# A change to a kernel

A Trainium2 kernel in Tile. Each change is traced through the code before it is run; then its result is given, and at the end why.

## The inputs

From the reference program:

~~~python
D_MODEL = 1024
BATCH = 1
SEQ = 512
DEPTH = 1
N_META = 16
POOL_WIDTH = D_MODEL // 2
POOL_WINDOWS = (2, 4, 8, 16)
POOL_GROUP = POOL_WIDTH // len(POOL_WINDOWS)
N_HEADS = 8
HEAD_DIM = 64
ATTN_WIDTH = N_HEADS * HEAD_DIM
Q_BLOCK = 128
RMS_EPS = 1e-6
IN_SIZES = (POOL_WIDTH, POOL_WIDTH, ATTN_WIDTH, ATTN_WIDTH, ATTN_WIDTH, ATTN_WIDTH, N_HEADS, D_MODEL, D_MODEL)
N_IN = 2 * POOL_WIDTH + 4 * ATTN_WIDTH + N_HEADS + 2 * D_MODEL
CHUNK = 64
TOKEN_BLOCK = 128
EPS = 1e-6
SB_HEADS = 8
SB_HEAD_DIM = 64
SB_WIDTH = SB_HEADS * SB_HEAD_DIM
MLA_HEADS = 8
MLA_NOPE_DIM = 64
MLA_ROPE_DIM = 32
MLA_QK_DIM = MLA_NOPE_DIM + MLA_ROPE_DIM
MLA_V_DIM = 64
MLA_Q_RANK = 384
MLA_KV_RANK = 256
MLA_WIDTH = MLA_HEADS * MLA_V_DIM
ROPE_THETA = 10000.0
MIX_WIDTH = SB_WIDTH + MLA_WIDTH
IN_SPLITS = (SB_WIDTH, 2 * SB_WIDTH, 3 * SB_WIDTH,
             3 * SB_WIDTH + MLA_Q_RANK,
             3 * SB_WIDTH + MLA_Q_RANK + MLA_KV_RANK)
PEER_HEADS = 8
PEER_N_KEYS = 128
def setup_inputs(seed=0):
    out = dict(first_inputs(seed))
    for name, value in second_inputs(seed + 1).items():
        if name != "x":
            out[name + "_2"] = value
    return out
def setup_inputs(seed=0):
    import zlib
    import numpy as np
    out = dict(_drawn_inputs(seed))
    spreads = {}
    factors = {'norm_g': 5.179,
     'attn_norm_2': 2.85,
     'cq_norm_2': 5.763,
     'ckv_norm_2': 3.749,
     'q_norm_2': 5.486,
     'k_norm_2': 6.265,
     'sb_out_norm_2': 5.436,
     'mla_out_norm_2': 5.411,
     'ffn_norm_2': 8.0,
     'peer_w_q_2': 5.318,
     'peer_sub_keys_2': 5.292,
     'peer_u_2': 5.856,
     'peer_v_2': 5.298}
    for name, (base, spread) in spreads.items():
        noise = np.random.default_rng([zlib.crc32(name.encode()), seed]).standard_normal(out[name].shape)
        drawn = base * np.exp(spread * noise) if base else spread * noise
        out[name] = __import__('jax').numpy.asarray(drawn.astype(out[name].dtype))
    for name, factor in factors.items():
        out[name] = (out[name] * factor).astype(out[name].dtype)
    return out
~~~

## The kernel

This version passes the check below. Parts that the changes do not touch are left out, as marked.

~~~python
import math
from contextlib import ExitStack
import numpy as np
import concourse.bass as bass
import concourse.tile as tile
from concourse import mybir
from concourse._compat import with_exitstack
F32 = mybir.dt.float32
F32R = mybir.dt.float32r
BF16 = mybir.dt.bfloat16
I32 = mybir.dt.int32
F16 = mybir.dt.float16
# ... lines 13 to 16 left out
PSUM = bass.MemoryType.PSUM
T = 512
TT = 4
D = 1024
KD = 8
NM = 16
H = 8
# ... lines 24 to 27 left out
INV_FREQ = [float(np.float32(1.0) / np.float32(10000.0 ** (j * 2.0 / 32.0))) for j in range(16)]
# ... lines 29 to 39 left out
def run_all(*gens):
    gens = [g for g in gens if g is not None]
    while gens:
        for g in list(gens):
            try:
                next(g)
            except StopIteration:
                gens.remove(g)
def drain(g):
    for _ in g:
        pass
@with_exitstack
def hybrid_mla_peer_kernel(ctx: ExitStack, tc: tile.TileContext, x, meta, gains, rows, bforget, wf, w1v, w1u, poolw,
                           wup, wout, pos, w2v, w2u, wcq, wckv, wuq, wukv, wo, wpq, skT, uT, peer_u, peer_v, out, stop=None):
    nc = tc.nc
# ... lines 55 to 62 stand in the diff
    ctx.enter_context(tc.manual_schedule())
    def bank(tag, bufs):
        return ps.tile([128, 512], F32, name=tag, tag=tag, bufs=bufs)
    def mm_bank():
        return bank("mm", 2)
    ident = glob.tile([128, 128], F32, name="ident")
    gain = glob.tile([128, NGAIN], F32, name="gain")
    mhalf = glob.tile([128, 8], F32, name="mhalf")
    bf_t = glob.tile([8, 1], F32, name="bf_t")
    xres = px.tile([128, TT, D], F32, name="xres", tag="xres")
    pA = ctx.enter_context(tc.tile_pool(name="pA", bufs=1))
    strmB = ctx.enter_context(ExitStack())
    pB = strmB.enter_context(tc.tile_pool(name="pB", bufs=1))
# ... lines 76 to 79 left out
    G.memset(ident, 1.0)
    G.affine_select(ident, ident, pattern=[[1, 128]], compare_op=OP.is_equal, fill=0.0, base=0, channel_multiplier=-1)
    G.memset(mhalf, -0.5)
    identb, mask_c, mask_s, mask_k = [pB.tile([128, 128], BF16, name=n) for n in ("identb", "mask_c", "mask_s", "mask_k")]
    junkb = pB.tile([128, D], BF16, name="junkb")
    stream = []
    for arr, n in ((w1v, 4), (w1u, 16), (wup, 4), (wout, 4), (w2v, 2), (w2u, 4), (wcq, 2), (wckv, 2), (wuq, 2), (wukv, 1),
                   (wo, 4), (wpq, 8)):
        for i in range(n):
            stream.append(arr[i])
# ... lines 90 to 100 left out
    def split_next():
        i = st["split"]
        if i < len(stream):
            r, n = raws.pop(i)
            hi = strm.tile([128, 2048], F32R, name="whi", tag="whi")
            lo = strm.tile([128, 2048], F32R, name="wlo", tag="wlo")
            S.activation(hi[:, :n], r[:, :n], AF.Copy)
# ... lines 108 to 110 left out
    def unit(k, n):
        i = st["use"]
        st["use"] += 1
        while st["split"] <= i:
            split_next()
            load_next()
        hi, lo = splits.pop(i)
        pat = "p (k n) -> p k n"
        return (hi[:, :k * n].rearrange(pat, k=k), lo[:, :k * n].rearrange(pat, k=k))
    def ahead():
        if st["split"] <= st["use"]:
            split_next()
            load_next()
    def mm3(o, L, R, start, stop):
        PE.matmul(o, L[0], R[0], start=start, stop=False)
        PE.matmul(o, L[0], R[1], start=False, stop=False)
        PE.matmul(o, L[1], R[0], start=False, stop=stop)
    def split_evac(hi, lo, src):
        S.activation(hi, src, AF.Copy)
        V.tensor_tensor(lo, src, hi.bitcast(F32), op=OP.subtract)
    def row_of(dst, name, eng=None):
        o, w = ROWS[name]
        (eng or nc.scalar).dma_start(dst, rows[:, o:o + w].to_broadcast([dst.shape[0], w]))
# ... lines 134 to 139 left out
    def col_of(pool, src, n, p=128):
        ss = small.tile([128, 1], F32, name="ss", tag="ss")
        S.activation(junkb[:p, :n], src, AF.Square, accum_out=ss[:p])
        return rstd_from_ss(ss[:p], n, p)
    def sel_of(pair, k, sl):
        return (pair[0][:, k, sl], pair[1][:, k, sl])
    def tok(tt):
        return slice(tt * 128, (tt + 1) * 128)
    def t_tile(u, m, rhs, nk, n=512, o=None):
        o = mm_bank() if o is None else o
        for k in range(nk):
            mm3(o[:, :n], sel_of(u, k, slice(m * 128, (m + 1) * 128)), rhs(k), k == 0, k == nk - 1)
        return o
    def mm_group(o, lhs, u, nk, k0=0, total=None):
        total = nk if total is None else total
        for k in range(nk):
            mm3(o, lhs(k0 + k), (u[0][:, k, :], u[1][:, k, :]), k0 + k == 0, k0 + k == total - 1)
    def tr_tile(src, cols, name="mm", bufs=2):
        b = bank(name, bufs)
        for i, c in enumerate(cols):
            PE.transpose(b[:, tok(i)], src[:, c * 128:(c + 1) * 128], ident)
        return b
    def tail(out_tile, a, b, c, tr, ev, after):
        ahead()
# ... lines 164 to 171 left out
    def weave(main, fill, rate):
        due = 0.0
        for _ in main:
            due += rate
            while due >= 1.0:
                next(fill, None)
                due -= 1.0
        for _ in fill:
            pass
# ... lines 181 to 198 left out
    with ExitStack() as c1:
# ... lines 200 to 287 left out
        V.tensor_tensor(wf2[1], wf_t, wf2[0].bitcast(F32), op=OP.subtract)
# ... lines 289 to 302 left out
        hx = lambda k: (hT[0][:, k, :], hT[1][:, k, :])
# ... lines 304 to 349 left out
        S.activation(fa, fa, AF.Exp, scale=-1.0)
        S.activation(fa, fa, AF.Ln, bias=1.0)
        V.tensor_scalar(fz, fz, -1.0, 0.0, op0=OP.mult, op1=OP.max)
        V.tensor_tensor_scan(C, fz, fa, 0.0, op0=OP.add, op1=OP.add)
# ... lines 354 to 359 left out
        for uu in range(2):
# ... lines 361 to 374 left out
        for uu in range(2):
# ... lines 376 to 384 left out
        def half_tile(u, m, rhs, o, part, nk=8):
            for k in range(part * nk // 2, (part + 1) * nk // 2):
                mm3(o, sel_of(u, k, slice(m * 128, (m + 1) * 128)), rhs(k), k == 0, k == nk - 1)
        def fill1():
# ... lines 389 to 404 left out
            for g in range(4):
# ... lines 406 to 410 left out
                while w < 2 << g:
                    w2 = t1([128, 528], "ws", bufs=2)
# ... lines 413 to 444 left out
        scs, sums = {}, {}
# ... lines 446 to 449 left out
        def meta_scores():
            for par in range(2):
                mi = mm_bank()
                pr = slice(64 * par, 64 * par + 64)
# ... lines 454 to 458 left out
        def att_a(qt, g):
            n = 128 * (qt + 1)
            sc = tB([128, 4, 528], "sc", tag="sc")
            sm = small.tile([128, 4], F32, name="sum1", tag="sum1")
# ... lines 463 to 467 left out
            for hh in range(4):
                h = 4 * g + hh
                pr = slice(64 * (h % 2), 64 * (h % 2) + 64)
# ... lines 471 to 474 left out
                V.tensor_tensor_reduce(sc[:, hh, n0:16 + n], s[:, :w], cb[:, h, n0:16 + n], -1.0,
                                       mnm[:, h:h + 1] if qt == 3 else big, op0=OP.add, op1=OP.min,
                                       accum_out=mn2[:, hh:hh + 1])
                S.activation(sc[:, hh, 0:16 + n], sc[:, hh, 0:16 + n], AF.Exp, scale=-1.0,
                             bias=mn2[:, hh:hh + 1], accum_out=sm[:, hh:hh + 1])
                yield
        def att_b(qt, g):
            n = 128 * (qt + 1)
            sc, sm = scs.pop((qt, g)), sums.pop((qt, g))
# ... lines 484 to 492 left out
            av = bank("av", 1)
            for hh in range(4):
                pt = bank("pt", 2)
                for j in range(qt + 1):
                    PE.transpose(pt[:, tok(j)], sc[:, hh, 16 + j * 128:16 + (j + 1) * 128], ident)
                pts = t1([128, 512], "pts", bufs=2)
# ... lines 499 to 506 left out
            zs = zz[:, qt, g * 256:(g + 1) * 256].rearrange("p (h d) -> p h d", h=4)
# ... lines 508 to 510 left out
        def attention1():
            steps = [(qt, g) for qt in range(4) for g in range(2)]
            prev = None
            for s in steps + [None]:
# ... lines 515 to 517 left out
                while done < 2:
                    done = 0
                    for gg in (ga, gb):
                        try:
                            next(gg)
# ... lines 523 to 526 left out
        weave(attention1(), fill1(), 0.45)
# ... lines 528 to 533 left out
        for uu in range(4):
            u = unit(8, 256)
            for m in range(2):
                o = t_tile(u, m, hx, 8)
                if m == 0:
                    ahead()
                S.activation(ga_t[:, 2 * uu + m, :], o, AF.Tanh, scale=0.5)
            c = uu
            b = bank("s" if c % 2 else "pt", 2)
            for tt in range(TT):
                PE.transpose(b[:, tok(tt)], zz[:, tt, c * 128:(c + 1) * 128], ident)
# ... lines 545 to 551 left out
        for uu in range(4):
            u = unit(8, 256)
            up = (u[0][:, 0:4, :], u[1][:, 0:4, :])
            ua = (u[0][:, 4:8, :], u[1][:, 4:8, :])
            for m in range(2):
                d = 2 * uu + m
                o2 = t_tile(ua, m, yax, 4, o=bank("pt", 2))
                o = t_tile(up, m, ypx, 4, o=bank("s", 2))
                if m == 0:
                    ahead()
                m1 = t1([128, 512], "th", bufs=2)
                m2 = t1([128, 512], "pts", bufs=2)
# ... lines 564 to 566 left out
                S.activation(mg[0][:, d, :], m1, AF.Copy, scale=0.5)
                V.scalar_tensor_tensor(mg[1][:, d, :], m1, 0.5, mg[0][:, d, :].bitcast(F32), op0=OP.mult, op1=OP.subtract)
        for tt in range(TT):
            nc.scalar.dma_start(xres[:, tt, :], x[tok(tt), :])
        h2 = (tA([128, 8, T], "h2_hi", F32R, tag="qk"), tA([128, 8, T], "h2_lo", F32R, tag="vz"))
        xs = tA([128, TT, D], "xs", tag="cb")
        sv = tB([128, 4, T], "sv", tag="ut")
        rr = glob.tile([128, TT, 2], F32, name="rr")
        ssq = {tt: small.tile([128, 2, 2], F32, name="ssq", tag="ssq") for tt in range(TT)}
        def add_half(tt, n, a):
            d = xres[:, tt, n * 512:(n + 1) * 512]
            V.tensor_tensor(d, d, a, op=OP.add)
            S.activation(junkb[:, :512], d, AF.Square, accum_out=ssq[tt][:, n, 0:1])
            V.tensor_tensor(d, d, frow[:, n * 512:(n + 1) * 512], op=OP.mult)
            S.activation(junkb[:, :512], d, AF.Square, accum_out=ssq[tt][:, n, 1:2])
        uv2 = []
        def last1(one, acc):
# ... lines 584 to 592 left out
            def c_(tt):
                for n in range(2):
                    sl = slice(n * 512, (n + 1) * 512)
                    V.scalar_tensor_tensor(xs[:, tt, sl], xres[:, tt, sl], rr[:, tt, 1:2], n2row[:, sl],
                                           op0=OP.mult, op1=OP.mult)
            def tr_(tt):
                names = (("mm", 2), ("mm", 2)) if tt % 2 == 0 else (("av", 1), ("mi", 1))
                bks[tt] = [tr_tile(xs[:, tt, :], range(4 * kk, 4 * kk + 4), *names[kk]) for kk in range(2)]
            def ev_(tt):
                for kk in range(2):
                    sl = (slice(None), slice(4 * kk, 4 * kk + 4), tok(tt))
                    split_evac(h2[0][sl], h2[1][sl], bks[tt][kk].rearrange("p (k t) -> p k t", k=4))
            vacc = []
            def after(tt):
                if tt == 0:
                    uv2.append(unit(4, 512))
                vacc.append(bank("s" if tt % 2 else "pt", 2))
                mm_group(vacc[tt][:, :], lambda k: sel_of(h2, k, tok(tt)), uv2[0], 4, 0, 8)
                if tt == 1:
                    ahead()
                if tt < 3:
                    return
                u = unit(4, 512)
                for t in range(TT):
                    mm_group(vacc[t][:, :], lambda k: sel_of(h2, k, tok(t)), u, 4, 4, 8)
                    if t == 0:
                        ahead()
                    S.copy(sv[:, t, :], vacc[t])
            tail(one, lambda tt: add_half(tt, 1, acc[tt]), b_, c_, tr_, ev_, after)
        for _ in tok_proj(lambda k, sl: sel_of(mg, k, sl), lambda tt, a: add_half(tt, 0, a), last1):
            pass
        for tt in range(TT):
            S.activation(xres[:, tt, :], xres[:, tt, :], AF.Copy, scale=rr[:, tt, 0:1])
    if stop == 1:
        for tt in range(TT):
            nc.sync.dma_start(out[tok(tt), :], xres[:, tt, :])
        return
    with ExitStack() as c2:
        p2 = c2.enter_context(tc.tile_pool(name="p2", bufs=1))
        def t2(shape, name, dt=F32, tag=None, bufs=None):
            return p2.tile(shape, dt, name=name, tag=tag or name, bufs=bufs)
# ... lines 634 to 647 stand in the diff
        row_of(mrow, "qk")
        crow = t2([128, 640], "crow")
        row_of(crow, "ckv")
        posf = t2([128, TT], "posf")
        V.tensor_copy(posf, posi)
# ... lines 653 to 659 stand in the diff
        cs = t2([128, 2, TT, 16], "cs")
        rn = t2([128, TT, 16], "rn")
        C1, C2 = 6.28125, 0.0019350051879882812
        C3 = 2.0 * math.pi - C1 - C2
        MAGIC = 12582912.0
        for w in range(2):
            d = cs[:, w]
            V.tensor_scalar(rn, ang, 1.0 / (2.0 * math.pi), 0.25 if w == 0 else 0.0, op0=OP.mult, op1=OP.add)
            V.tensor_scalar(rn, rn, MAGIC, MAGIC, op0=OP.add, op1=OP.subtract)
            V.scalar_tensor_tensor(d, rn, -C1, ang, op0=OP.mult, op1=OP.add)
            V.scalar_tensor_tensor(d, rn, -C2, d, op0=OP.mult, op1=OP.add)
            V.scalar_tensor_tensor(d, rn, -C3, d, op0=OP.mult, op1=OP.add)
            if w == 0:
                V.tensor_scalar(d, d, math.pi / 2.0, None, op0=OP.add)
            V.tensor_scalar(d, d, 3.1415925, -3.1415925, op0=OP.min, op1=OP.max)
# ... lines 675 to 681 stand in the diff
        ck2 = t2([128, 2, 2, T], "ck2", F32R, tag="ck")
        krot = t2([128, TT, 32], "krot")
        sspe = t2([128, TT], "sspe")
        mqk = {}
        def rope_ops(dst, src, tt, heads):
            c = cs[:, 0, tt, :].unsqueeze(1).to_broadcast([128, heads, 16])
            s = cs[:, 1, tt, :].unsqueeze(1).to_broadcast([128, heads, 16])
            ra = t2([128, 8, 16], "ra", bufs=2)[:, :heads]
            rb = t2([128, 8, 16], "rb", bufs=2)[:, :heads]
            a, b = src[:, :, 0:16], src[:, :, 16:32]
            G.tensor_tensor(ra, a, c, op=OP.mult)
            G.tensor_tensor(rb, b, s, op=OP.mult)
            ra2 = t2([128, 8, 16], "ra", bufs=2)[:, :heads]
            rb2 = t2([128, 8, 16], "rb", bufs=2)[:, :heads]
            G.tensor_tensor(ra2, a, s, op=OP.mult)
            G.tensor_tensor(rb2, b, c, op=OP.mult)
            G.tensor_tensor(dst[:, :, 0:16], ra, rb, op=OP.subtract)
            G.tensor_tensor(dst[:, :, 16:32], ra2, rb2, op=OP.add)
        def prep():
            cn = {}
            lat = lambda tt: (lambda k: sel_of(h2, k, tok(tt)))
            def cq_tile(us, tt):
                o = mm_bank()
                mm_group(o[:, :384], lat(tt), us[0], 4, 0, 8)
                if tt == 3:
                    ahead()
                yield
                mm_group(o[:, :384], lat(tt), us[1], 4, 4, 8)
# ... lines 710 to 715 left out
            def ck_tile(us, tt):
                o = mm_bank()
                mm_group(o[:, :288], lat(tt), us[0], 4, 0, 8)
                if tt == 3:
                    ahead()
                yield
                mm_group(o[:, :288], lat(tt), us[1], 4, 4, 8)
                S.activation(junkb[:, :32], o[:, 256:288], AF.Square, accum_out=sspe[:, tt:tt + 1])
# ... lines 724 to 730 left out
            def c_T(which, dst, tt):
                src = cn.pop((which, tt))
                nk = src.shape[1] // 128
                b = tr_tile(src, range(nk))
                split_evac(dst[:, 0, :, tok(tt)], dst[:, 1, :, tok(tt)], b[:, :nk * 128].rearrange("p (k t) -> p k t", k=nk))
                yield
            def uq_half(us, tt, n):
# ... lines 738 to 740 left out
                o = mm_bank()
                mm_group(o[:, :384], lambda k: (cq2[:, 0, k, tok(tt)], cq2[:, 1, k, tok(tt)]), us[n], 3)
# ... lines 743 to 750 left out
            def q_norm(tt):
                q = cn["qn", tt]
                ss8 = small.tile([128, 8], F32, name="ss8", tag="ss8")
                V.tensor_reduce(ss8, cn.pop(("ss", tt)), axis=AX.X, op=OP.add)
# ... lines 755 to 759 left out
            def uk_half(u, tt, n):
# ... lines 761 to 763 left out
                o = mm_bank()
                for k in range(2):
                    mm3(o, (ck2[:, 0, k, tok(tt)], ck2[:, 1, k, tok(tt)]), sel_of(u, k, slice(n * 512, (n + 1) * 512)),
# ... lines 767 to 772 left out
                V.tensor_copy(mv[:, tt, n * 256:(n + 1) * 256].rearrange("p (h d) -> p h d", h=4), ov[:, :, 64:128])
# ... lines 774 to 776 left out
            def k_norm(tt):
                kn = cn["kn", tt]
                ss8 = small.tile([128, 8], F32, name="ss8", tag="ss8")
                V.tensor_reduce(ss8, cn.pop(("ss", tt))[:, :, 0:64], axis=AX.X, op=OP.add)
# ... lines 781 to 787 left out
            def heads_T(which, tt, hg):
                if which not in mqk:
                    mqk[which] = tA([96, 8, T], "m" + which, tag="qk" if which == "qn" else "vz")
                src, dst = cn[which, tt], mqk[which]
                b = mm_bank()
                for hh in range(4):
                    PE.transpose(b[:96, tok(hh)], src[:, 4 * hg + hh, :], ident)
                bv = b[:96, :].rearrange("p (h t) -> p h t", h=4)
                (S.copy if hg else V.tensor_copy)(dst[:, 4 * hg:4 * hg + 4, tok(tt)], bv)
                yield
            us = [unit(4, 384), unit(4, 384)]
            lo_eng["e"] = G
            for tt in range(TT):
                yield from cq_tile(us, tt)
            us = [unit(4, 288), unit(4, 288)]
            for tt in range(TT):
                yield from c_T("q", cq2, tt)
            for tt in range(TT):
                yield from ck_tile(us, tt)
            us = [unit(3, 384), unit(3, 384)]
            for tt in range(TT):
                yield from c_T("k", ck2, tt)
            yield from uq_half(us, 0, 0)
            yield from uq_half(us, 0, 1)
            for tt in range(1, TT):
                if tt == 3:
                    yield from heads_T("qn", 0, 0)
                    yield from heads_T("qn", 0, 1)
                nq = q_norm(tt - 1)
                next(nq)
                yield from uq_half(us, tt, 0)
                if tt == 3:
                    lo_eng["e"] = V
                    ahead()
                yield from nq
                yield from uq_half(us, tt, 1)
            u = unit(2, 1024)
            nq = q_norm(3)
            next(nq)
            yield from heads_T("qn", 1, 0)
            yield from heads_T("qn", 1, 1)
            yield from nq
            yield from heads_T("qn", 2, 0)
            yield from heads_T("qn", 2, 1)
            yield from uk_half(u, 0, 0)
            yield from uk_half(u, 0, 1)
            nk = k_norm(0)
            next(nk)
            yield from heads_T("qn", 3, 0)
            yield from uk_half(u, 1, 0)
            yield from nk
            yield from heads_T("qn", 3, 1)
            yield from uk_half(u, 1, 1)
            for tt in (1, 2, 3):
                nk = k_norm(tt)
                next(nk)
                yield from heads_T("kn", tt - 1, 0)
                if tt < 3:
                    yield from uk_half(u, tt + 1, 0)
                yield from nk
                yield from heads_T("kn", tt - 1, 1)
                if tt < 3:
                    yield from uk_half(u, tt + 1, 1)
                if tt == 2:
                    ahead()
            yield from heads_T("kn", 3, 0)
            yield from heads_T("kn", 3, 1)
        def z_bank(i):
# ... lines 856 to 902 stand in the diff
                    V.tensor_scalar(ms[i][:, :w], zs[i][:, :w], 0.0, None, op0=OP.max)
                    S.activation(es[i][:, :w], es[i][:, :w], AF.Exp, scale=-1.0)
# ... lines 905 to 936 stand in the diff
        row_of(mix, "mix")
        row_of(frow2, "ffn")
        mxs = (tB([128, 4, T], "mxs_hi", F32R, tag="sc"), tB([128, 4, T], "mxs_lo", F32R, tag="sc"))
        mxm = (tB([128, 4, T], "mxm_hi", F32R, tag="ut"), t2([128, 4, T], "mxm_lo", F32R, tag="cq"))
        todo = []
        keep = {}
        def o_norm(src, key, half, dst, tt):
            def n0():
                keep[key] = col_of(p2, src, T)
            def n1():
                V.scalar_tensor_tensor(src, src, keep.pop(key), mix[:, half * 512:(half + 1) * 512], op0=OP.mult, op1=OP.mult)
            def n2():
                b = tr_tile(src, range(4), "mi", 1)
# ... lines 950 to 992 stand in the diff
                        V.reciprocal(rs, sm[qt])
                        V.tensor_tensor(ml.rearrange("p (h d) -> p h d", h=8), av.rearrange("p (h d) -> p h d", h=8),
                                        rs.unsqueeze(2).to_broadcast([128, 8, 64]), op=OP.mult)
                        todo.extend(o_norm(ml, ("m", qt), 1, mxm, qt))
                yield
        for qt in range(TT):
            todo.extend(o_norm(sso[:, qt, :], ("s", qt), 0, mxs, qt))
        cnt = 0
        for _ in ml_attention():
            cnt += 1
            if todo and cnt % 2 == 0:
                todo.pop(0)()
        while len(todo) > 1:
            todo.pop(0)()
# ... lines 1007 to 1011 left out
        def add_half2(tt, n, a):
            d = xres[:, tt, n * 512:(n + 1) * 512]
            V.tensor_tensor(d, d, a, op=OP.add)
            S.activation(junkb[:, :512], d, AF.Square, accum_out=ssf[tt][:, n:n + 1])
        def last2(one, acc):
# ... lines 1017 to 1021 left out
            def c_(tt):
                for n in range(2):
                    sl = slice(n * 512, (n + 1) * 512)
                    V.scalar_tensor_tensor(xt3[:, tt, sl], xres[:, tt, sl], rsf[tt], frow2[:, sl], op0=OP.mult, op1=OP.mult)
            def tr_(tt):
                names = (("mm", 2), ("mm", 2)) if tt % 2 == 0 else (("av", 1), ("mi", 1))
                bks[tt] = [tr_tile(xt3[:, tt, :], range(4 * kk, 4 * kk + 4), *names[kk]) for kk in range(2)]
            def ev_(tt):
                for kk in range(2):
                    sl = (slice(None), slice(4 * kk, 4 * kk + 4), tok(tt))
                    split_evac(h3[0][sl], h3[1][sl], bks[tt][kk].rearrange("p (k t) -> p k t", k=4))
            def after(tt):
                if tt == 1:
                    st["q0"] = unit(8, 256)
                    qbanks.extend([bank("s", 2), bank("pt", 2)])
                for m in {1: (0,), 2: (1,), 3: (0, 1)}.get(tt, ()):
                    sl = slice(256, 512) if tt == 3 else slice(0, 256)
                    for k in range(KD):
                        mm3(qbanks[m][:, sl], sel_of(st["q0"], k, slice(m * 128, (m + 1) * 128)), sel_of(h3, k, sl),
                            k == 0, k == KD - 1)
            tail(one, lambda tt: add_half2(tt, 1, acc[tt]), b_, c_, tr_, ev_, after)
            lo_eng["e"] = G
            ahead()
        qbanks = []
        mxl = lambda k, sl: sel_of(mxs, k, sl) if k < 4 else sel_of(mxm, k - 4, sl)
        for _ in tok_proj(mxl, lambda tt, a: add_half2(tt, 0, a), last2):
            todo.pop(0)()
    strmB.close()
    if stop == 2:
        for tt in range(TT):
            nc.sync.dma_start(out[tok(tt), :], xres[:, tt, :])
# ... lines 1053 to 1055 left out
    pP = ctx.enter_context(tc.tile_pool(name="pP", bufs=1))
# ... lines 1057 to 1073 left out
    for s in range(128):
        if s + 1 < 128:
            order.append(("v", s + 1))
        if NAHEAD <= s + NX + 1 < 128:
            order.append(("u", s + NX + 1))
# ... lines 1079 to 1081 left out
    def raw_load():
        if so["i"] < len(order):
            kind, j = order[so["i"]]
            r = rfree.pop(0)
            nc.sync.dma_start(r, uT[j] if kind == "u" else vrows[j])
            raw2.append((kind, j, r))
# ... lines 1088 to 1090 left out
    def prep_half(kind, j, n):
        if n == 0:
            k2, j2, r = raw2.pop(0)
# ... lines 1094 to 1099 left out
        src = r[:, n * 512:(n + 1) * 512]
        S.activation(hi, src, AF.Copy)
        (G if kind == "u" or j < NAHEAD - 1 else V).tensor_tensor(lo, src, hi.bitcast(F32), op=OP.subtract)
        (uw if kind == "u" else vw)[j, n] = (hi, lo)
        if n == 1:
            rfree.append(r)
# ... lines 1106 to 1109 left out
    def u_stage(j):
        o = mm_bank()
# ... lines 1112 to 1120 left out
    hx = lambda k: (h3[0][:, k, :], h3[1][:, k, :])
# ... lines 1122 to 1145 left out
    def route(h, banks):
# ... lines 1147 to 1173 left out
        row = tR([128, TT, 16, 2], "row", F16, bufs=1)
        col = tR([128, TT, 16, 2], "col", F16, bufs=1)
# ... lines 1176 to 1179 left out
        for nm, dst, code, table, w in (("a", Ia, row, t0, 18), ("b", Ja, col, t1_, 16)):
            e = tR([128, TT, 16, w], "oh" + nm, F16, bufs=1)
            work.append((nm, dst, code, table, w, e))
        for nm, dst, code, table, w, e in work:
# ... lines 1184 to 1188 left out
        for nm, dst, code, table, w, e in work:
            V.tensor_tensor(e, e, table.unsqueeze(2).to_broadcast([128, TT, 16, w]), op=OP.mult)
        e2s = []
        for nm, dst, code, table, w, e in work:
# ... lines 1193 to 1197 left out
        for (nm, dst, code, table, w, e), e2 in zip(work, e2s):
# ... lines 1199 to 1201 left out
        for (nm, dst, code, table, w, e), e3 in zip(work, e3s):
# ... lines 1203 to 1242 left out
    sm = tR([128, TT, 8], "psm")
    V.tensor_reduce(sm, gg, axis=AX.X, op=OP.add)
    V.reciprocal(sm, sm)
    V.tensor_tensor(gg, gg, sm.unsqueeze(3).to_broadcast([128, TT, 8, 16]), op=OP.mult)
# ... lines 1247 to 1252 left out
        for n, src in enumerate((Ia, Ja, gg)):
# ... lines 1254 to 1307 left out
    gi = {"load": 0, "use": 0}
# ... lines 1309 to 1316 left out
    def gather_step():
# ... lines 1318 to 1333 left out
        gi["use"] += 1
        gather_load()
    ob = [bank("s", 2), bank("s", 2), bank("pt", 2), bank("pt", 2), bank("av", 1), bank("mi", 1)]
    def w_stage(j, gl):
        V.tensor_tensor(gl, gl, gslot(j), op=OP.mult)
        hi = tV([128, ND], "w_hi", F32R, bufs=2)
        lo = tV([128, ND], "w_lo", F32R, bufs=2)
        S.activation(hi, gl, AF.Copy)
        V.tensor_tensor(lo, gl, hi.bitcast(F32), op=OP.subtract)
        return hi, lo
    def v_half(j, n, w):
        hv = vw.pop((j, n))
        for tt in range(3):
            mm3(ob[2 * tt + n], (w[0][:, tok(tt)], w[1][:, tok(tt)]), hv, j == 0, j == 127)
# ... lines 1348 to 1351 left out
    for j in range(9 + NR, NAHEAD):
        run_ahead(j)
        while nb < ND // NB and nb * (NAHEAD - 10 - NR) <= (j - 8 - NR) * (ND // NB):
            pend.append(build(0, nb))
            nb += 1
            if len(pend) > 1:
                build_mm(pend.pop(0))
# ... lines 1359 to 1368 left out
    w = w_stage(0, gl.pop(0))
    for s in range(128):
# ... lines 1371 to 1373 left out
        def other(n):
            if gi["use"] < int(gdue):
                gather_step()
            if todo and s >= begin[todo[0][0]]:
                p, b = todo[0]
                if b * span <= (s - begin[p] + 1) * (ND // NB):
                    nxt.append(build(p, b))
                    todo.pop(0)
# ... lines 1382 to 1394 left out
        w2 = w_stage(s + 1, gl.pop(s + 1)) if s + 1 < 128 else None
# ... lines 1396 to 1398 left out
        if gi["use"] < int(gdue):
# ... lines 1400 to 1403 left out
        w = w2
        jobs = nxt
    assert not todo and not jobs
    while gi["use"] < len(items):
# ... lines 1408 to 1415 left out
def _units(w, n):
    k, c = w.shape
    return np.ascontiguousarray(w.reshape(k // 128, 128, c // n, n).transpose(2, 1, 0, 3).reshape(c // n, 128, -1))
def _chunks(w, n, kc):
    k, c = w.shape
    a = w.reshape(k // (128 * kc), kc, 128, c // n, n).transpose(3, 0, 2, 1, 4)
    return np.ascontiguousarray(a.reshape(-1, 128, kc * n))
def _cols(v):
    return np.asarray(v).reshape(-1, 128).T
def lay_out(i):
    i = {k: np.asarray(v) for k, v in i.items()}
    w1 = i["w_in"][0]
    w1v = np.concatenate([w1[:, 2048:2560], w1[:, 2560:3072]], axis=1)
    w1u = np.concatenate([w1[:, 1024:2048], w1[:, 0:1024], w1[:, 3080:5128]], axis=1)
    up, ua = i["w_up_pool"][0], i["w_up_attn"][0]
    w2 = i["w_in_2"][0]
    gains = _cols(i["pool_scale"])
    rows = np.concatenate([i[n].reshape(1, -1) for n in ("norm_g", "final_norm_g", "attn_norm_2", "ffn_norm_2", "cq_norm_2",
                                                         "ckv_norm_2", "q_norm_2", "k_norm_2", "sb_out_norm_2",
                                                         "mla_out_norm_2")], axis=1)
    return {
        "x": i["x"][0],
        "meta": i["meta_tokens"],
        "gains": np.ascontiguousarray(gains),
        "rows": np.ascontiguousarray(rows),
        "bforget": np.ascontiguousarray(i["b_forget"].reshape(8, 1)),
        "wf": np.ascontiguousarray(i["w_in"][0][:, 3072:3080].reshape(8, 128, 8).transpose(1, 0, 2)),
        "w1v": _chunks(w1v, 512, 4),
        "w1u": _units(w1u, 256),
        "poolw": np.ascontiguousarray(i["pool_w"][0].transpose(1, 0, 2)),
        "wup": np.concatenate([_units(up, 256), _units(ua, 256)], axis=2),
# ... lines 1447 to 1453 stand in the diff
        "wukv": _units(i["w_ukv_2"][0], 1024),
        "wo": _chunks(i["w_o_2"][0], 512, 4),
        "wpq": _units(i["peer_w_q_2"][0], 256),
        "skT": np.ascontiguousarray(i["peer_sub_keys_2"][0].transpose(3, 1, 0, 2).reshape(128, 16, 128)),
        "uT": np.ascontiguousarray(i["peer_u_2"][0].reshape(128, 128, 8, 128).transpose(1, 3, 2, 0).reshape(128, 128, 1024)),
        "peer_u": i["peer_u_2"][0],
        "peer_v": i["peer_v_2"][0],
    }
def kernel(**inputs):
    import concourse.bacc as _bacc
    from concourse.bass_utils import run_bass_kernel_spmd as _run
    nc = _bacc.Bacc("TRN2", target_bir_lowering=False, num_devices=1)
    arrays, args = {}, []
    for name, a in lay_out(inputs).items():
        a = np.ascontiguousarray(a)
        arrays[f"in_{name}"] = a
        args.append(nc.dram_tensor(f"in_{name}", a.shape, mybir.dt.from_np(a.dtype), kind="ExternalInput").ap())
    args.append(nc.dram_tensor("out_0", (T, D), F32, kind="ExternalOutput").ap())
# ... lines 1472 to 1475 left out
~~~

## The check

Each version is built for the chip and then run in the instruction-level simulator with its race detector on. The run must end, and the outputs must be finite and agree with the reference within bounds. A version can fail by a data race, a semaphore race, a deadlock, NaN or inf, wrong values, a read of memory that it has not written, or a refusal by the build. The simulator fills memory that was never written with NaN and refuses most reads of bytes that still belong to an earlier tile. Tile gives a tile its slot at its first write; tiles of one tag take their slots in the order in which the code first writes them, while other ready work may be reordered; a deadlock over slots is found when the kernel is built.

## Change 1, to the kernel above

~~~diff
--- before.py
+++ after.py
@@ -55,8 +55,8 @@
     V, S, G, PE = nc.vector, nc.scalar, nc.gpsimd, nc.tensor
     glob = ctx.enter_context(tc.tile_pool(name="glob", bufs=1))
     scr = ctx.enter_context(tc.tile_pool(name="scr", bufs=1, space=bass.MemoryType.DRAM))
+    px = ctx.enter_context(tc.tile_pool(name="px", bufs=1, side="right"))
     strm_stack = ctx.enter_context(ExitStack())
-    px = ctx.enter_context(tc.tile_pool(name="px", bufs=1, side="right"))
     strm = strm_stack.enter_context(tc.tile_pool(name="strm", bufs=2, side="right"))
     small = ctx.enter_context(tc.tile_pool(name="small", bufs=4))
     ps = ctx.enter_context(tc.tile_pool(name="ps", bufs=1, space=PSUM))
@@ -634,14 +634,14 @@
         hx = lambda k: (h2[0][:, k, :], h2[1][:, k, :])
         sq = tB([128, 4, T], "sq", tag="sc")
         sk = tB([128, 4, T], "sk", tag="sc")
-        def sqk(dst, scl):
-            for uu in range(2):
-                u = unit(8, 256)
-                for m in range(2):
-                    o = t_tile(u, m, hx, 8)
-                    if m == 0:
-                        ahead()
-                    S.activation(dst[:, 2 * uu + m, :], o, AF.Copy, scale=scl)
+        def sqk_half(dst, scl, us, m, part, live):
+            if part == 0:
+                live["o"] = mm_bank()
+            o = live["o"]
+            for k in range(4 * part, 4 * part + 4):
+                mm3(o, sel_of(us, k, slice((m % 2) * 128, (m % 2 + 1) * 128)), hx(k), k == 0, k == KD - 1)
+            if part == 1:
+                S.activation(dst[:, m, :], o, AF.Copy, scale=scl)
         posi = t2([128, TT], "posi", I32)
         nc.scalar.dma_start(posi, pos)
         mrow = t2([128, 192], "mrow")
@@ -653,7 +653,10 @@
         invf = t2([128, 16], "invf")
         for j in range(16):
             G.memset(invf[:, j:j + 1], INV_FREQ[j])
-        sqk(sq, 0.125)
+        usq, usk = unit(8, 256), unit(8, 256)
+        live = {}
+        for part in range(2):
+            sqk_half(sq, 0.125, usq, 0, part, live)
         ang = t2([128, TT, 16], "ang")
         V.tensor_tensor(ang, posf.unsqueeze(2).to_broadcast([128, TT, 16]),
                         invf.unsqueeze(1).to_broadcast([128, TT, 16]), op=OP.mult)
@@ -675,7 +678,29 @@
             S.activation(d, d, AF.Sin)
         V.tensor_scalar(mrow[:, 0:96], mrow[:, 0:96], 96.0 ** -0.5, None, op0=OP.mult)
         S.preload_act_table_set("natural_log_exp_and_others")
-        sqk(sk, 1.0)
+        for part in range(2):
+            sqk_half(sk, 1.0, usk, 0, part, live)
+        ready = {0}
+        def heads_qk():
+            uq_, uk_ = usq, usk
+            for m in range(1, 4):
+                if m == 2:
+                    uq_ = unit(8, 256)
+                for part in range(2):
+                    sqk_half(sq, 0.125, uq_, m, part, live)
+                    if part == 1 and m == 1:
+                        ahead()
+                    yield
+                if m == 2:
+                    uk_ = unit(8, 256)
+                for part in range(2):
+                    sqk_half(sk, 1.0, uk_, m, part, live)
+                    if part == 1:
+                        ready.add(m)
+                        if m == 1:
+                            ahead()
+                    yield
+            ahead()
         so_ = tA([128, 2, TT, T], "so", tag="cb")
         sso, mv = so_[:, 0], so_[:, 1]
         cq2 = t2([128, 2, 3, T], "cq2", F32R, tag="cq")
@@ -856,47 +881,47 @@
             return bank("mi", 1) if i % 3 == 2 else bank("s", 2)
         def z_bank4(i):
             return (mm_bank if i % 2 else lambda: bank("s", 2))()
-        def a_T(i, f, qt, heads, pts):
-            n = 128 * (qt + 1)
+        def segs(step):
+            c, r_ = 0, []
+            for h, qt in step:
+                n = 128 * (qt + 1)
+                r_.append((h, qt, c, n))
+                c += n
+            return r_, c
+        def a_T(i, f, step, pts):
+            sg, w = segs(step)
             pt = bank("pt", 2)
-            for gi in range(len(heads)):
-                for j in range(qt + 1):
-                    c = gi * n + j * 128
-                    PE.transpose(pt[:, c:c + 128], f[:, c:c + 128], ident)
-            w = len(heads) * n
+            for c in range(0, w, 128):
+                PE.transpose(pt[:, c:c + 128], f[:, c:c + 128], ident)
             pts[i] = t2([128, 512], "pts", bufs=2)
             (S.copy if i % 2 else V.tensor_copy)(pts[i][:, :w], pt[:, :w])
-        def a_V(i, qt, heads, pts, src, avs):
-            n = 128 * (qt + 1)
-            if qt not in avs:
-                avs[qt] = bank("av", 1)
-            for gi, h in enumerate(heads):
+        def a_V(i, step, pts, src, av, col):
+            for h, qt, c, n in segs(step)[0]:
                 for j in range(qt + 1):
-                    c = gi * n + j * 128
-                    PE.matmul(avs[qt][:, h * 64:(h + 1) * 64], pts[i][:, c:c + 128], src[:, j, h * 64:(h + 1) * 64],
-                              start=(j == 0), stop=(j == qt))
+                    PE.matmul(av[:, col(h, qt):col(h, qt) + 64], pts[i][:, c + j * 128:c + (j + 1) * 128],
+                              src[:, j, h * 64:(h + 1) * 64], start=(j == 0), stop=(j == qt))
             pts.pop(i)
-        def sb_attention():
-            steps = [(0, (0, 2, 4, 6)), (0, (1, 3, 5, 7)), (1, (0, 2)), (1, (4, 6)), (1, (1, 3)), (1, (5, 7))]
-            steps += [(qt, (h,)) for qt in (2, 3) for h in range(H)]
+        def sb_attention(fill):
+            steps = []
+            for m in range(4):
+                a, b = 2 * m, 2 * m + 1
+                steps += [((a, 0), (a, 2)), ((b, 0), (b, 2)), ((a, 1), (b, 1)), ((a, 3),), ((b, 3),)]
             n_ = len(steps)
             zs, es, ms, fs, pts, avs = {}, {}, {}, {}, {}, {}
             def scores(i):
-                qt, heads = steps[i]
-                n = 128 * (qt + 1)
+                while i // 5 not in ready:
+                    next(fill)
                 z = zs[i] = z_bank(i)
-                for gi, h in enumerate(heads):
+                for h, qt, c, n in segs(steps[i])[0]:
                     pr = slice(64 * (h % 2), 64 * (h % 2) + 64)
-                    PE.matmul(z[:, gi * n:(gi + 1) * n], sq[pr, h // 2, tok(qt)], sk[pr, h // 2, 0:n], start=True, stop=False)
-                    PE.matmul(z[:, (gi + 1) * n - 128:(gi + 1) * n], identb, mask_s, start=False, stop=True)
-            def left(i):
-                return len(steps[i][1]) * 128 * (steps[i][0] + 1)
+                    PE.matmul(z[:, c:c + n], sq[pr, h // 2, tok(qt)], sk[pr, h // 2, 0:n], start=True, stop=False)
+                    PE.matmul(z[:, c + n - 128:c + n], identb, mask_s, start=False, stop=True)
             scores(0)
             for i in range(n_ + 3):
                 if i + 1 < n_:
                     scores(i + 1)
                 if i < n_:
-                    w = left(i)
+                    w = segs(steps[i])[1]
                     es[i] = t2([128, 512], "sbe", bufs=2)
                     ms[i] = t2([128, 512], "sbm", bufs=2)
                     S.activation(es[i][:, :w], zs[i][:, :w], AF.Abs)
@@ -905,32 +930,35 @@
                 yield
                 if 0 <= i - 1 < n_:
                     p = i - 1
-                    qt, heads = steps[p]
-                    n, w = 128 * (qt + 1), left(p)
+                    sg, w = segs(steps[p])
                     f = fs[p] = t2([128, 512], "sbf", bufs=3)
-                    for gi in range(len(heads)):
-                        rv_ = slice((gi + 1) * n - 1, gi * n - 1 if gi else None, -1)
+                    for h, qt, c, n in sg:
+                        rv_ = slice(c + n - 1, c - 1 if c else None, -1)
                         V.tensor_tensor_scan(f[:, rv_], ms[p][:, rv_], es[p][:, rv_], 0.0, op0=OP.add, op1=OP.add)
                     V.tensor_tensor(f[:, :w], zs[p][:, :w], f[:, :w], op=OP.subtract)
                     zs.pop(p), es.pop(p), ms.pop(p)
                 if i < n_:
-                    S.activation(es[i][:, :w_of(i)], es[i][:, :w_of(i)], AF.Ln, bias=1.0)
+                    w = segs(steps[i])[1]
+                    S.activation(es[i][:, :w], es[i][:, :w], AF.Ln, bias=1.0)
                 if 0 <= i - 2 < n_:
-                    a_T(i - 2, fs.pop(i - 2), *steps[i - 2], pts)
+                    a_T(i - 2, fs.pop(i - 2), steps[i - 2], pts)
                 yield
                 if 0 <= i - 1 < n_:
-                    w = left(i - 1)
+                    w = segs(steps[i - 1])[1]
                     S.activation(fs[i - 1][:, :w], fs[i - 1][:, :w], AF.Exp)
                 if 0 <= i - 3 < n_:
-                    qt, heads = steps[i - 3]
-                    a_V(i - 3, qt, heads, pts, sv, avs)
-                    if i - 3 == n_ - 1 or steps[i - 2][0] != qt:
-                        V.tensor_copy(sso[:, qt, :], avs.pop(qt))
-                yield
-        def w_of(i):
-            qt = 0 if i < 2 else 1 if i < 6 else 2 if i < 14 else 3
-            return 384 if qt == 2 else 512
-        weave(sb_attention(), prep(), 1)
+                    m = (i - 3) // 5
+                    if m not in avs:
+                        avs[m] = bank("av", 1)
+                    a_V(i - 3, steps[i - 3], pts, sv, avs[m], lambda h, qt: qt * 128 + (h % 2) * 64)
+                    if (i - 3) % 5 == 4:
+                        V.tensor_copy(sso[:, :, m * 128:(m + 1) * 128], avs.pop(m).rearrange("p (t d) -> p t d", t=4))
+                yield
+        def fill2():
+            yield from heads_qk()
+            yield from prep()
+        fill = fill2()
+        weave(sb_attention(fill), fill, 1.1)
         mqT, mkT = mqk["qn"], mqk["kn"]
         rows2 = t2([128, 2, D], "rows2", tag="ck")
         mix, frow2 = rows2[:, 0, :], rows2[:, 1, :]
@@ -950,43 +978,47 @@
                 split_evac(dst[0][:, :, tok(tt)], dst[1][:, :, tok(tt)], b.rearrange("p (k t) -> p k t", k=4))
             return [n0, n1, n2]
         def ml_attention():
-            steps = [(0, (0, 1, 2, 3)), (0, (4, 5, 6, 7)), (1, (0, 1)), (1, (2, 3)), (1, (4, 5)), (1, (6, 7))]
-            steps += [(qt, (h,)) for qt in (2, 3) for h in range(H)]
+            steps = []
+            for g in range(2):
+                steps.append(tuple((h, 0) for h in range(4 * g, 4 * g + 4)))
+            for g in range(4):
+                steps.append(((2 * g, 1), (2 * g + 1, 1)))
+            steps += [((h, qt),) for qt in (2, 3) for h in range(H)]
             n_ = len(steps)
             zs, fs, pts, avs, sm = {}, {}, {}, {}, {}
             def scores(i):
-                qt, heads = steps[i]
-                n = 128 * (qt + 1)
                 z = zs[i] = z_bank4(i)
-                for gi, h in enumerate(heads):
-                    PE.matmul(z[:, gi * n:(gi + 1) * n], mqT[:, h, tok(qt)], mkT[:, h, 0:n], start=True, stop=False)
-                    PE.matmul(z[:, (gi + 1) * n - 128:(gi + 1) * n], identb, mask_k, start=False, stop=True)
+                for h, qt, c, n in segs(steps[i])[0]:
+                    PE.matmul(z[:, c:c + n], mqT[:, h, tok(qt)], mkT[:, h, 0:n], start=True, stop=False)
+                    PE.matmul(z[:, c + n - 128:c + n], identb, mask_k, start=False, stop=True)
             for i in range(3):
                 scores(i)
             for i in range(n_ + 2):
                 if i + 3 < n_:
                     scores(i + 3)
                 if i < n_:
-                    qt, heads = steps[i]
-                    n, w, nh = 128 * (qt + 1), w_of(i), len(heads)
+                    sg, w = segs(steps[i])
+                    nh, qt = len(sg), sg[0][1]
                     if qt not in sm:
                         sm[qt] = small.tile([128, 8], F32, name="sm8", tag="sm8")
                     nm = small.tile([128, 4], F32, name="nm", tag="nm")
                     V.tensor_reduce(nm[:, :nh], zs[i][:, :w].rearrange("p (h n) -> p h n", h=nh), axis=AX.X, op=OP.max,
                                     negate=True)
                     f = fs[i] = t2([128, 512], "sbf", bufs=3)
-                    for gi, h in enumerate(heads):
-                        S.activation(f[:, gi * n:(gi + 1) * n], zs[i][:, gi * n:(gi + 1) * n], AF.Exp,
-                                     bias=nm[:, gi:gi + 1], accum_out=sm[qt][:, h:h + 1])
+                    for gi, (h, qt, c, n) in enumerate(sg):
+                        S.activation(f[:, c:c + n], zs[i][:, c:c + n], AF.Exp, bias=nm[:, gi:gi + 1],
+                                     accum_out=sm[qt][:, h:h + 1])
                     zs.pop(i)
                 yield
                 if 0 <= i - 1 < n_:
-                    a_T(i - 1, fs.pop(i - 1), *steps[i - 1], pts)
+                    a_T(i - 1, fs.pop(i - 1), steps[i - 1], pts)
                 yield
                 if 0 <= i - 2 < n_:
-                    qt, heads = steps[i - 2]
-                    a_V(i - 2, qt, heads, pts, mv, avs)
-                    if i - 2 == n_ - 1 or steps[i - 1][0] != qt:
+                    qt = steps[i - 2][0][1]
+                    if qt not in avs:
+                        avs[qt] = bank("av", 1)
+                    a_V(i - 2, steps[i - 2], pts, mv, avs[qt], lambda h, qt: h * 64)
+                    if i - 2 == n_ - 1 or steps[i - 1][0][1] != qt:
                         av = avs.pop(qt)
                         rs = small.tile([128, 8], F32, name="rs8", tag="rs8")
                         ml = t2([128, 512], "mlo", tag="sbe", bufs=2)
@@ -1447,7 +1479,7 @@
         "wout": _chunks(i["w_out"][0], 512, 4),
         "pos": np.ascontiguousarray(i["positions_2"].reshape(4, 128).T),
         "w2v": _chunks(w2[:, 1024:1536], 512, 4),
-        "w2u": _units(w2[:, 0:1024], 256),
+        "w2u": _units(np.concatenate([w2[:, 0:256], w2[:, 512:768], w2[:, 256:512], w2[:, 768:1024]], axis=1), 256),
         "wcq": _chunks(w2[:, 1536:1920], 384, 4),
         "wckv": _chunks(w2[:, 1920:2208], 288, 4),
         "wuq": _units(i["w_uq_2"][0], 384),
~~~

### Trace

1. The hunks in order.
- Hunk 1: `px` is entered before `strm_stack`; both still precede `strm`.
- Hunk 2: `sqk` becomes `sqk_half`, 4 k-steps per call, with the "mm" bank kept in `live["o"]`.
- Hunk 3: `usq`, `usk` are taken together (tags whi/wlo, `bufs=2`); `sq` m=0 is computed.
- Hunk 4: `sk` m=0, then generator `heads_qk` for m=1..3, with `ready` and `ahead()` calls.
- Hunk 5: `segs`, new `a_T`, `a_V`, `steps`, `scores`; banks "s", "mi", "pt", "av".
- Hunk 6: scan slices, `sso` copy per head pair, `fill2`, rate 1.1; `w_of` is removed.
- Hunk 7: `ml_attention` rewritten onto `segs`.
- Hunk 8: the `w2u` column order.

2. Hunk 1. An empty `ExitStack` allocates nothing. The pool order stays `px`, then `strm`.

3. Layout. The units become u0 = columns 0:256 (q chunks 0,1), u1 = 512:768 (k chunks 0,1), u2 = 256:512 (q 2,3), u3 = 768:1024 (k 2,3). `usq` = u0, `usk` = u1; at m == 2 `uq_` = u2, then `uk_` = u3. The slice `(m % 2) * 128` picks the chunk inside the unit, and `dst[:, m, :]` matches. `k == 0` falls in part 0 and `k == KD - 1` in part 1.

4. Weight slots: can three splits be live on two slots? Write the use counter relative to u0.
- `unit`, `unit`: use=2, split=2. Slots hold u0, u1. The earlier unit's last readers (`vacc` matmuls) are already emitted.
- sq m=1 part 1 is the last read of u0; `ahead()` sees 2<=2 and splits u2 into u0's slot; split=3, use=2.
- sk m=1 part 1 is the last read of u1; `ahead()` tests 3<=2, false, nothing is split.
- m=2: `unit` pops u2, use=3. After sq m=2, `unit` runs `while split <= 3` and splits u3 into u1's slot, whose readers are all emitted.
- The final `ahead()`: 4<=4, splits wcq[0] into u2's slot, after sq m=3.
- `prep` begins with `unit(4, 384), unit(4, 384)`: the second splits wcq[1] into u3's slot, after sk m=3.
Each split follows the last emitted read of the tile it displaces. `load_next` is left out.

5. `live["o"]` and "mm". sq and sk halves run strictly in sequence, so `live["o"]` is never overwritten mid-group. `sb_attention` uses `z_bank` ("s", "mi"), "pt" and "av", never "mm". The open group keeps its bank to itself.

6. Who writes `sq`, `sk` before `scores(i)`? Steps 5m..5m+4 use heads 2m, 2m+1, so `h // 2` = m = `i // 5`. `while i // 5 not in ready: next(fill)` advances the fill until `ready.add(m)`, which follows both activations of chunk m. `fill` is called from within the main generator and is not itself running then. `ready` is complete after 12 yields, long before the fill ends, so no StopIteration arises. `sk[pr, m, 0:n]` lies inside the 512 written columns.

7. Step shapes. Widths: (a,0),(a,2) gives c=0,n=128 and c=128,n=384, total 512; likewise for b; (a,1),(b,1) gives 256+256; (a,3) and (b,3) give 512. All fit one bank. n_ = 20. z lifetimes are unchanged: `zs[p]` is read at trip p+1 after `scores(p + 2)`, three live tiles over s, s, mi.

8. Written-bits in `scores`. Each segment runs `start=True` over `z[:, c:c + n]`, then the mask matmul adds on its last 128 columns, before the next segment starts. The next `start=True` clears bits, not data, and the earlier segment is finished. Values hold.

9. The step `((a, 1), (b, 1))`. With a = 2m, b = 2m+1, `pr = slice(64 * (h % 2), 64 * (h % 2) + 64)` gives 0:64 for a and 64:128 for b. For i = 2 the TensorE order into one bank `z` is:
- A: `z[:, 0:256]` from `sq[0:64, 0, tok(1)]`, `sk[0:64, 0, 0:256]`, row position 0.
- M: `z[:, 128:256]` from `identb`, `mask_s`, all 128 rows.
- B: `z[:, 256:512]` from `sq[64:128, ...]`, row position 64.
- M: `z[:, 384:512]`.
The removed list paired (0,2,4,6), (1,3,5,7), (0,2), (4,6), (1,3), (5,7): one parity per bank throughout. `meta_scores` also takes `mi = mm_bank()` once per `par`. This step is the first shown to put both parities in one bank.

10. Is A against B a bank collision? The Trainium skill, PSUM — Partial Sum Buffer, states that different row tiles may not access one bank at the same time, that software must synchronise them, and that two such TensorE writes into one bank and quadrant raise the collision error. A and B both write all 128 partitions of the same bank. Tile gives two TensorE instructions queue order only, and no semaphore or separate tile stands between A and B.

11. Does M close it? M uses all rows, so it overlaps the rows of both A and B, and the same page states that matmuls start and complete in program order. Physically this may keep A and B apart. The Trainium skill does not say that an intervening full-array matmul counts as the synchronisation required. M is a bf16 matmul of 128 columns with no wait attached. In the removed code the same M stood between segments, and the parity was still kept per bank. No printed line synchronises A with B; the hazard stands, for i = 2, 7, 12, 17.

12. `a_V` and "av". `col` = qt*128 + (h % 2)*64 covers 0..511 in 8 disjoint ranges. Each group starts at j == 0 and ends at j == qt before the next starts, K = 128 throughout. At (i-3) % 5 == 4 all 8 ranges are written. The view `p (t d)` with t=4 puts qt on t and the head pair on d, into `sso[:, :, m*128:(m+1)*128]`. The copy is emitted before the next `bank("av", 1)`.

13. Scans. `slice(c + n - 1, c - 1 if c else None, -1)`: c=0,n=128 gives 127..0; c=128,n=384 gives 511..128. The Ln width is recomputed for step i. `a_T` transposes every 128 block up to w.

14. Tag "qk". `mqk["qn"]` displaces `h2_hi`, whose last readers (`heads_qk`, `cq_tile`, `ck_tile`) come earlier in the same fill stream. The changed rate moves only the interleave.

15. `ml_attention`. The steps equal the old ones; widths 512, 512, 384, 512 equal `w_of`. Operands are `mqT[:, h, ...]` from partition 0 for every head, one row position. `col` = h*64 is as before.

16. Weighing. Layout, slots, written-bits, indices and write-before-read all close on printed lines. One fault remains: two different row tiles writing one PSUM bank at step i = 2, emitted on every schedule. The doubt is whether the full-row mask matmul between them is accepted as separation, in which case the version passes; a refusal at build time is a smaller possibility. The forecast is a PSUM bank conflict.

Verdict before the run: it fails with a data race (chance of passing: 42 in 100).

### Result

The version failed with a data race.

~~~text
PsumBankConflict: PSUM bank conflict (core 0): PE WRITE(mi_3230) and the earlier PE WRITE(mi_3230) both use PSUM bank 6, partitions 0-31, and nothing orders them: the earlier instruction is PE instruction #2047 and engine PE is only synchronized with PE instructions through #1998. PSUM collision: two Tensor Engine matmuls from different row tiles (stationary operands at SBUF partitions 0 and 64, tiling mode 64x128) write the same PSUM bank quadrant (partitions 0-127 and 0-127) without ordering. The PE array runs different row tiles of one tiling mode concurrently; on trn2 this is NRT error 1004 (PSUM_COLLISION) at 4 or more fp32 columns per matmul and silently wrong sums at 1-2 columns.
Prior Instruction I-3231 :  PE Matmult out=[dt.float32@mi_3230_set:[[512, 128], [1, 256]]] in=[dt.float32@sk_3059_set:[[2048, 64], [1, 256]], dt.float32@sq_3058_set+128:[[2048, 64], [1, 128]]] start_tensor_calc=True stop_tensor_calc=False tile_size=(64, 128) tile_position=(0, 0) 
Current Instruction I-3233 :  PE Matmult out=[dt.float32@mi_3230_set+256:[[512, 128], [1, 256]]] in=[dt.float32@sk_3059_set+131072:[[2048, 64], [1, 256]], dt.float32@sq_3058_set+131200:[[2048, 64], [1, 128]]] start_tensor_calc=True stop_tensor_calc=False tile_size=(64, 128) tile_position=(64, 0) 
~~~

## Trying a fix

Steps 9 to 11 found this: `mi_3230` is `z` for i = 2, I-3231 is head 0 at `tile_position=(0, 0)`, I-3233 head 1 at (64, 0). A repair needs one parity per bank: 1280 columns per head need three banks, so six steps per `m`, with every five-step index moved.

~~~diff
--- before.py
+++ after.py
@@ -906,9 +906,9 @@
             for m in range(4):
                 a, b = 2 * m, 2 * m + 1
-                steps += [((a, 0), (a, 2)), ((b, 0), (b, 2)), ((a, 1), (b, 1)), ((a, 3),), ((b, 3),)]
+                steps += [((a, 0), (a, 2)), ((b, 0), (b, 2)), ((a, 1),), ((b, 1),), ((a, 3),), ((b, 3),)]
             n_ = len(steps)
             zs, es, ms, fs, pts, avs = {}, {}, {}, {}, {}, {}
             def scores(i):
-                while i // 5 not in ready:
+                while i // 6 not in ready:
                     next(fill)
                 z = zs[i] = z_bank(i)
@@ -948,9 +948,9 @@
                     S.activation(fs[i - 1][:, :w], fs[i - 1][:, :w], AF.Exp)
                 if 0 <= i - 3 < n_:
-                    m = (i - 3) // 5
+                    m = (i - 3) // 6
                     if m not in avs:
                         avs[m] = bank("av", 1)
                     a_V(i - 3, steps[i - 3], pts, sv, avs[m], lambda h, qt: qt * 128 + (h % 2) * 64)
-                    if (i - 3) % 5 == 4:
+                    if (i - 3) % 6 == 5:
                         V.tensor_copy(sso[:, :, m * 128:(m + 1) * 128], avs.pop(m).rearrange("p (t d) -> p t d", t=4))
                 yield
~~~

Each `z` now holds one head, so one row position; the next tile in its slot waits for the readers of the last. `n_` becomes 24, `z_bank` still has three live tiles over three banks, and the eight `av` ranges are complete at the sixth step. The 256-column scan runs 255 to 0. The new risk is the changed interleave with `prep` at rate 1.1, or a fault in left-out lines; both look small, since the fill keeps its own order. Chance of passing: 87 in 100.

The patched version passed the check.

The run confirms that one row position per score tile satisfies the check; the patched version was not run on a chip. The patch cures the fault. The try says that a repair needs one parity per bank, which is too strong: the rule asks that writes from different row tiles of one tiling mode into one bank and quadrant be synchronised, so a wait between them would also meet it. Nor does one parity force six steps in general: heads of one parity from different pairs could share a step, as the removed list had them. The six steps follow from keeping each pair `m` to itself. The patch gives up the shared 512-column step for heads `a` and `b` at `qt` 1, for two 256-column steps, so 24 steps instead of 20. The rest of the regrouping stays. `ml_attention` needs no such repair: its operands all start at partition 0.

## Why change 1 failed

The Trainium skill, PSUM — Partial Sum Buffer, decides it: different row tiles must not write one bank at once, and software must synchronise them. Before the change, each step's heads in `sb_attention` had one parity.

On a chip, overlapping writes of this kind raise the collision error or give silently wrong sums, by that page. Whether the full-row mask matmul between them prevents the overlap on silicon is not settled (not run).

The trace in hindsight. The forecast of a PSUM bank conflict was right. Steps 9 and 10 decided it, and they hold. The doubt of steps 11 and 16, whether the full-row mask matmul counts as separation, is settled for the checker: it does not. For the chip that doubt stays open. The build accepted the kernel, so no refusal came. Step 4 rested on left-out lines: `load_next`, the end of `split_next`, and the starting values of `use` and `split`. Step 9's remark on `meta_scores` rested on a partly printed body. The patched version passed, so the first fault hid no second one that the check finds.

To carry over. When matmuls that use only part of the array's rows are regrouped so that they share one PSUM bank, compute each matmul's operand start partition. Where two writes into one bank and quadrant come from different row tiles of one tiling mode, give each row tile its own PSUM tile or order the writes with a wait or an explicit drain. A full-row matmul emitted between the two writes does not order them for the checker.
